# A change to a kernel

A Trainium2 kernel in Tile. Each change is traced through the code before it is run; then its result is given, and at the end why.

## The inputs

From the reference program:

~~~python
D_MODEL = 1024
BATCH = 1
SEQ = 256
DEPTH = 1
GRID_W = 64
CTX_LEN = 256
EPS = 1e-6
N_MOD = 6
D_HY = 512
HY_ORDER = 2
HY_BANDS = 16
HY_EMB = 1 + 2 * HY_BANDS
HY_FFN = 64
HY_DECAY_TARGET = 1e-2
HY_FAST_PCT = 0.3
HY_SLOW_PCT = 1.5
NA_HEADS = 8
HEAD_DIM = 64
D_NA = NA_HEADS * HEAD_DIM
WIN_ROWS = 8
WIN_COLS = 16
ROPE_THETA = 10000.0
NEG_INF = -1e30
PEER_HEADS = 8
PEER_N_KEYS = 128
PEER_N_EXPERTS = PEER_N_KEYS * PEER_N_KEYS
PEER_TOPK = 16
PEER_D_KEY = 256
PEER_D_HALF = PEER_D_KEY // 2
PEER_BLOCK = 128
COL_HY = 0
COL_Q = COL_HY + 3 * D_HY
COL_K = COL_Q + D_NA
COL_V = COL_K + D_NA
COL_G_HY = COL_V + D_NA
COL_G_NA = COL_G_HY + D_MODEL
N_PROJ = COL_G_NA + D_MODEL
DEPTH_2 = 2
N_HEADS = 8
HEAD_DIM_2 = 128
N_KV_HEADS = 2
Q_PER_KV = N_HEADS // N_KV_HEADS
ATTN_WIDTH = N_HEADS * HEAD_DIM_2
KV_WIDTH = N_KV_HEADS * HEAD_DIM_2
IDX_HEADS = 8
IDX_DIM = 64
TOPK_MAX = 256
Q_BLOCK = 128
ROPE_THETA_2 = 500000.0
ROPE_FRACTION = 4
SSD_EXPAND = 2
SSD_HEAD_DIM = 64
def setup_inputs(seed=0):
    out = dict(first_inputs(seed))
    for name, value in second_inputs(seed + 1).items():
        if name != "x":
            out[name + "_2"] = value
    return out
def setup_inputs(seed=0):
    import zlib
    import numpy as np
    out = dict(_drawn_inputs(seed))
    spreads = {}
    factors = {'q_norm_g': 5.428,
     'k_norm_g': 4.98,
     'na_rpb': 13.408,
     'ssd_conv_b_2': 4.934,
     'ssd_norm_w_2': 3.517,
     'ffn_conv_b_2': 5.364,
     'norm_final_w_2': 8.05,
     'hy_sin_freq': 3.373,
     'norm_ffn_w_2': 4.513}
    for name, (base, spread) in spreads.items():
        noise = np.random.default_rng([zlib.crc32(name.encode()), seed]).standard_normal(out[name].shape)
        drawn = base * np.exp(spread * noise) if base else spread * noise
        out[name] = jnp.asarray(drawn.astype(out[name].dtype))
    for name, factor in factors.items():
        out[name] = (out[name] * factor).astype(out[name].dtype)
    return out
~~~

## The kernel

This version passes the check below. Parts that the changes do not touch are left out, as marked.

~~~python
from contextlib import ExitStack
import numpy as np
import concourse.bass as bass
from concourse import mybir
F32 = mybir.dt.float32
F32R = mybir.dt.float32r
F16 = mybir.dt.float16
F8 = mybir.dt.float8e4
U32 = mybir.dt.uint32
I32 = mybir.dt.int32
AF = mybir.ActivationFunctionType
ALU = mybir.AluOpType
AX = mybir.AxisListType
PSUM = bass.MemoryType.PSUM
D = 1024
T = 256
KB = 8
EPS = 1e-6
NEG = -1e30
LOW = -3e38
N_ACT = 88
RING = 88
# ... lines 23 to 28 stand in the diff
    return np.ascontiguousarray(
        w.reshape(k // 128, 128, n // 128, 128).transpose(2, 1, 0, 3)
    ).reshape(n // 128, 128, k)
def _units_wide(w):
    k, n = w.shape
    return np.ascontiguousarray(
        w.reshape(2, k // 256, 128, n // 256, 256).transpose(3, 0, 2, 1, 4)
    ).reshape(n // 128, 128, k)
def _col(v):
    return v.reshape(-1, 128).T
def _consts():
    f32 = np.float32
    c = {}
    c["ident"] = np.eye(128, dtype=f32)
    c["ones"] = np.full((128, 128), 1.0 / D, f32)
    c["one1"] = np.ones((128, 128), f32)
# ... lines 45 to 53 left out
    inv = (f32(10000.0) ** (-np.arange(16, dtype=f32) / f32(16))).astype(f32)
    pos = np.where((d < 32)[:, None], (t // 64)[None, :], (t % 64)[None, :]).astype(f32)
    ang = (pos * inv[idx][:, None]).astype(f32).astype(np.float64)
    c["na_cos"] = np.cos(ang).astype(f32)
    c["na_sin"] = np.sin(ang).astype(f32)
# ... lines 59 to 65 left out
    def rope(rot, width):
        half = rot // 2
        iv = (f32(500000.0) ** (-np.arange(0, rot, 2, dtype=f32) / f32(rot))).astype(f32)
        cs = np.ones((128, T), f32)
        sn = np.zeros((128, T), f32)
        pm = np.zeros((128, 128), f32)
        for q in range(128):
            e = q % width
            if e < rot:
                a = (t.astype(f32) * iv[e % half]).astype(f32).astype(np.float64)
                cs[q] = np.cos(a)
                sn[q] = np.sin(a)
                if e < half:
                    pm[q + half, q] = -1.0
                else:
                    pm[q - half, q] = 1.0
        return cs, sn, pm
    c["a_cos"], c["a_sin"], c["a_perm"] = rope(32, 128)
    c["i_cos"], c["i_sin"], c["i_perm"] = rope(16, 64)
# ... lines 85 to 87 left out
    fw = np.stack([cw, sw], 1).astype(f32)
    c["dft"] = np.ascontiguousarray(fw.reshape(2, 128, 2, T).transpose(1, 0, 2, 3)).reshape(128, 1024)
    iw = np.stack([cw.T / T, -sw.T / T], 1).astype(f32)
    c["idft"] = np.ascontiguousarray(iw.reshape(2, 128, 2, T).transpose(1, 0, 2, 3)).reshape(128, 1024)
    tt = np.linspace(0.0, 1.0, T, dtype=f32)
    ww = (f32(2.0 * np.pi / T) * np.arange(T, dtype=f32)).astype(f32)
    bands = np.linspace(1e-4, 15.0, 16, dtype=f32)
    a = (bands[None, :] * ww[:, None]).astype(f32).astype(np.float64)
    feats = np.concatenate([tt[:, None], np.cos(a), -np.sin(a)], 1).astype(f32)
    ft = np.zeros((128, T), f32)
    ft[:33] = feats.T
    c["feats"] = ft
    deltas = np.abs(np.linspace(np.log(1e-2) / 1.5, np.log(1e-2) / 0.3, 512, dtype=f32))
    dec = np.exp((-tt[:, None] * deltas[None, :]).astype(f32).astype(np.float64)).astype(f32)
# ... lines 102 to 111 stand in the diff
    c["iota16"] = np.broadcast_to(np.arange(16, dtype=f32), (128, 16)).copy()
    return c
def _pack_consts(names):
    c = _consts()
    off, cols, n = {}, [], 0
    for k in names:
        a = c[k]
        off[k] = (n, a.shape[1])
        n += a.shape[1]
        cols.append(a)
    return np.ascontiguousarray(np.concatenate(cols, 1)), off
C0 = ["ident", "ones", "one1", "feats"]
# ... lines 124 to 131 stand in the diff
    x = np.concatenate([i["x"][0], i["ctx"][0]], 0)
    f["xc"] = np.ascontiguousarray(x.T.reshape(KB, 128, 2 * T).transpose(1, 0, 2)).reshape(128, KB * 2 * T)
    f["cc"] = np.ascontiguousarray(
        np.stack([i["c"][0], i["c_ctx"]], 1).reshape(KB, 128, 2).transpose(1, 0, 2)
    ).reshape(128, KB * 2)
    wa = i["w_ada"][0]
    f["w_ada"] = np.ascontiguousarray(wa.T).reshape(48, 128, D)
# ... lines 139 to 144 left out
    def rows(v):
        o = np.zeros((128, v.shape[1]), np.float32)
        o[: v.shape[0]] = v
        return o
    small = np.stack([i["hy_f1_b"][0], i["hy_f2_b"][0], i["hy_f3_b"][0], i["hy_sin_freq"][0]], 1)
    vec = [
# ... lines 151 to 155 left out
        ("cb", _col(i["hy_conv_b"][0])),
# ... lines 157 to 164 left out
    f["vec1"] = np.ascontiguousarray(np.concatenate([v for _, v in vec], 1))
    f["f4"] = np.ascontiguousarray(i["hy_f4_w"][0])
    f["bv"] = np.ascontiguousarray(np.tile(b[None, V0:G0], (128, 1)))
    row = np.arange(4)
    col = np.arange(64)
    cs = np.clip(col - 8, 0, 48)
    ok = (col[None, :] >= cs[:, None]) & (col[None, :] < cs[:, None] + 16)
    dr = np.arange(4)[None, :] - row[:, None] + 7
    dc = np.clip(col[None, :] - col[:, None], -15, 15) + 15
    bias = i["na_rpb"][0][:, dr[:, None, :, None], dc[None, :, None, :]]
    bias = np.where(ok[None, None, :, None, :], bias, np.float32(NEG)).astype(np.float32)
    f["rpb"] = np.ascontiguousarray(bias.reshape(16, 128, 256))
    def half(wt):
        k, n = wt.shape
        return np.ascontiguousarray(
            wt.reshape(4, 128, n // 256, 2, 128).transpose(2, 1, 3, 0, 4)
        ).reshape(n // 256, 128, 1024)
# ... lines 182 to 185 left out
    f["keys"] = np.ascontiguousarray(i["peer_keys"][0].reshape(16, 128, 128).transpose(2, 0, 1)).reshape(128, 2048)
    f["pu"] = np.ascontiguousarray(
        i["peer_u"][0].reshape(128, 128, KB, 128).transpose(0, 3, 2, 1)
    ).reshape(128, 128, 1024)
    f["pv"] = np.ascontiguousarray(i["peer_v"][0].reshape(128, 128, 1024))
    for l in range(2):
        w = i["w_in_2"][l]
        o = np.cumsum([0, 1024, 256, 256, 512, 64, 8, 2048, 3072, 32, 1024, 1024])
        seg = {n: w[:, o[j]:o[j + 1]] for j, n in enumerate(
            ["q", "k", "v", "qi", "ki", "wi", "z", "xbc", "dt", "ga", "gs"])}
        f[f"wi{l}"] = _units(np.concatenate(
            [seg["q"], seg["k"], seg["qi"], seg["ki"], seg["ki"], seg["xbc"], seg["ga"], seg["gs"]], 1))
        f[f"wn{l}"] = _units_wide(np.concatenate([seg["v"], seg["z"]], 1))
        sm = np.concatenate([seg["dt"], seg["wi"]], 1)
        f[f"ws{l}"] = np.ascontiguousarray(sm.reshape(KB, 128, 40).transpose(1, 0, 2)).reshape(128, 320)
        cw = i["ssd_conv_w_2"][l]
        fw = i["ffn_conv_w_2"][l]
        vec = [
# ... lines 204 to 207 left out
            ("cb", _col(i["ssd_conv_b_2"][l])),
# ... lines 209 to 215 left out
        f[f"vec2{l}"] = np.ascontiguousarray(np.concatenate([v for _, v in vec], 1))
        f[f"wpa{l}"] = _units(i["w_proj_attn_2"][l])
        f[f"wps{l}"] = _units(i["w_proj_ssd_2"][l])
        f[f"wo{l}"] = _units(i["w_out_2"][l])
        f[f"wu{l}"] = _units(i["ffn_w_up_2"][l])
        f[f"wd{l}"] = np.ascontiguousarray(i["ffn_w_down_2"][l].reshape(NF, 128, 1024))
    f["c0"] = _pack_consts(C0)[0]
    f["c1"] = _pack_consts(C1)[0]
# ... lines 224 to 230 stand in the diff
    for k, w in widths:
        o[k] = n
        n += w
    return o, n
V1, V1N = _offsets([("n1", 8), ("n2", 8), ("bada", 48), ("bin", 40), ("cw", 36), ("cb", 12), ("qg", 1), ("kg", 1),
                    ("skip", 8), ("hyv", 4), ("f1", 64), ("f2", 64), ("f3", 64)])
V2, V2N = _offsets([("nm", 8), ("nf", 8), ("nl", 8), ("cw", 96), ("cb", 24), ("nw", 16), ("fw", 132), ("fb", 44),
                    ("dtb", 32), ("alog", 32), ("dsk", 32)])
class Stream:
# ... lines 240 to 251 left out
    def add(self, ap, split=True, lo="v"):
        self.units.append((ap, split, lo))
    def dma_to(self, n):
        nc = self.b.nc
        while self.n_dma < min(n, len(self.units)):
            ap = self.units[self.n_dma][0]
            w = ap.shape[1]
# ... lines 259 to 261 left out
            for f in self.side.pop(self.n_dma, ()):
                f()
            self.n_dma += 1
    def split_to(self, n):
        nc = self.b.nc
        while self.n_split < min(n, len(self.units)):
            j = self.n_split
            self.n_split += 1
            ap, split, lo_eng = self.units[j]
            self.dma_to(j + 1)
            if not split:
                continue
            f = ap.shape[1]
            t = self.raw.pop(j)
            hi = self.b.wp.tile([128, 1024], F32R, tag="whi", name="whi", bufs=self.H)
            lo = self.b.wp.tile([128, 1024], F32R, tag="wlo", name="wlo", bufs=self.H)
            nc.scalar.activation(hi[:, :f], t[:, :f], AF.Copy)
            eng = nc.vector if lo_eng == "v" else nc.gpsimd
            eng.tensor_tensor(lo[:, :f], t[:, :f], hi[:, :f].bitcast(F32), op=ALU.subtract)
            self.hl[j] = (hi, lo)
    def next(self, width=128):
        j = self.pos
        self.pos += 1
        ap, split, _ = self.units[j]
        f = ap.shape[1]
        self.split_to(j + 1)
        self.dma_to(j + self.R)
        self.split_to(j + self.ahead)
        if not split:
            return self.raw.pop(j)[:, :f].rearrange("p (k n) -> p k n", n=width)
        hi, lo = self.hl.pop(j)
        return tuple(a[:, :f].rearrange("p (k n) -> p k n", n=width) for a in (hi, lo))
class Bg:
# ... lines 295 to 300 stand in the diff
        for _ in range(n):
            for g in list(self.q):
                try:
                    next(g)
                except StopIteration:
                    self.q.remove(g)
    def spend(self, us):
        self.purse = min(self.purse + us, us) if self.purse > 0 else self.purse + us
        while self.purse > 0 and self.q:
            try:
                c = next(self.q[0])
            except StopIteration:
                self.q.pop(0)
                continue
# ... lines 315 to 320 stand in the diff
def _run(gen):
    for _ in gen:
        pass
class Builder:
    def __init__(self, tc, I, out, dbg=None):
        self.tc = tc
        self.nc = tc.nc
        self.I = I
        self.out = out
        self.dbg = dbg or (lambda name, ap: None)
        self.bg = Bg()
        self.manual = False
    def mm(self, out, lhsT, rhs, start=True, stop=True):
        self.nc.tensor.matmul(out, lhsT, rhs, start=start, stop=stop)
    def mm3(self, out, w, x, kbs, first=True, last=True, ks=None):
# ... lines 336 to 339 left out
        for a, c in seq:
            for k in range(kbs):
                kx = k if ks is None else ks + k
                self.mm(out, a[:, k, :], c[:, kx, :], start=first and n == 0, stop=last and n == 3 * kbs - 1)
                n += 1
    def mm3t(self, out, ws, x, tsl):
        xhi, xlo = x
        n, k0, kn = 0, 0, sum(w[0].shape[1] for w in ws)
        for whi, wlo in ws:
            kbs = whi.shape[1]
            for a, c in ((whi, xhi), (whi, xlo), (wlo, xhi)):
                for k in range(kbs):
                    self.mm(out, c[:, k0 + k, tsl], a[:, k, :], start=n == 0, stop=n == 3 * kn - 1)
                    n += 1
            k0 += kbs
    def split(self, hi, lo, src, hi_eng="s"):
        nc = self.nc
        if hi_eng == "s":
            nc.scalar.activation(hi, src, AF.Copy)
        else:
            nc.vector.tensor_copy(hi, src)
        nc.vector.tensor_tensor(lo, src, hi.bitcast(F32), op=ALU.subtract)
    def shifted(self, hi, lo, tmp, x, mul, r, sh):
        nc = self.nc
        nc.vector.scalar_tensor_tensor(tmp, x, mul, r, op0=ALU.mult, op1=ALU.mult)
        nc.scalar.activation(hi, tmp, AF.Identity, bias=sh)
        nc.vector.scalar_tensor_tensor(lo, tmp, sh, hi.bitcast(F32), op0=ALU.add, op1=ALU.subtract)
    def rstd(self, ps, sq, r, x3):
# ... lines 368 to 370 left out
        for k in range(KB):
            self.mm(ps, self.c0("ones"), sq[:, k, :], start=k == 0, stop=k == KB - 1)
# ... lines 373 to 375 left out
    def c0(self, key):
        o = {"ident": 0, "ones": 128, "one1": 256, "feats": 384}[key]
        w = 256 if key == "feats" else 128
        return self.c0t[:, o:o + w]
    def build(self, stages=("first", "peer", "l0", "l1"), x_in=None, final=True):
        nc, tc, I = self.nc, self.tc, self.I
        with ExitStack() as ctx:
# ... lines 383 to 389 left out
            self.ident = self.c0t[:, 0:128]
            self.xT = self.gp.tile([128, KB, T], F32, name="xT", tag="xs")
# ... lines 392 to 396 left out
            else:
                nc.gpsimd.dma_start(self.c0t, I["c0"])
# ... lines 399 to 404 left out
            with tc.tile_pool(name="c3", bufs=1) as cp:
                self.cp = cp
                c3t = cp.tile([128, 1920], F32, name="c3t")
                nc.gpsimd.dma_start(c3t, I["c3"])
# ... lines 409 to 422 stand in the diff
                        self.vec2 = cp.tile([128, V2N], F32, name="vec2", tag="vec2")
                        nc.gpsimd.dma_start(self.vec2, I[f"vec2{l}"])
                        self.mixer(l)
                        self.ffn(l)
# ... lines 427 to 430 left out
    def add_units(self, stages):
        I, st = self.I, self.st
        if "first" in stages:
            for n in range(8):
                st.add(I["w_adak"][n], split=False)
                st.add(I["w_ada"][n], split=False)
            late = list(range(16, 48))
# ... lines 438 to 440 left out
            for n, u in enumerate(main):
                st.add(u)
                if n >= 4 and late:
                    st.add(I["w_ada"][late.pop(0)], split=False)
            assert not late
# ... lines 446 to 455 left out
                st.add(I["pu"][n])
            for s in self.peer_order():
                st.add(I["pu"][s[1]] if s[0] == "u" else I["pv"][s[1]])
        for l in range(2):
# ... lines 460 to 472 stand in the diff
                st.add(w[n])
            for n in range(8):
                st.add(I[f"wpa{l}"][n])
            for n in range(8):
# ... lines 477 to 487 left out
    def peer_order(self):
        seq, u = [], N_ACT
        for v in range(128):
            while u < 128 and u < min(RING + v, N_ACT + (3 * v + 3) // 2):
                seq.append(("u", u))
                u += 1
            seq.append(("v", v))
        return seq
    def first_block(self):
        nc, tc, I, st, bg = self.nc, self.tc, self.I, self.st, self.bg
        v1 = lambda k, j=0: self.vec1[:, V1[k] + j:V1[k] + j + 1]
        with ExitStack() as ctx:
# ... lines 500 to 518 left out
            dp = ctx.enter_context(tc.tile_pool(name="fd", bufs=1))
            def pacc(n=T):
                return ps.tile([128, n], F32, tag="acc", name="acc", bufs=2)
            cs = dp.tile([128, KB, 2], F32, name="cs")
# ... lines 523 to 530 left out
            sync(cs, I["cc"].rearrange("p (k t) -> p k t", t=2))
# ... lines 532 to 543 left out
                    a = ps.tile([128, 512], F32, tag=("acc", "hy")[j], name="crb", bufs=2)
# ... lines 545 to 551 left out
                sq = dp.tile([128, KB, T], F32, tag="vn", name="sq")
# ... lines 553 to 594 left out
            bg.drain()
            self.dbg("hx", hxh)
            qr = dp.tile([128, 4, T], F32, name="qr")
            vn = dp.tile([128, 4, 512], F32, name="vn", tag="vn")
# ... lines 599 to 615 left out
            for n in range(2):
                ws = [self.nxt(256), self.nxt(256)]
# ... lines 618 to 623 left out
            bg.drain()
# ... lines 625 to 634 left out
            bg.drain()
# ... lines 636 to 665 left out
    def ada_row(self, n, cols):
        w = self.st.next(D)[:, 0, :]
        for j in range(cols):
            self.nc.vector.tensor_tensor_reduce(
                out=self.junk, in0=w, in1=self.cr[j], scale=1.0,
                scalar=self.vec1[:, V1["bada"] + n:V1["bada"] + n + 1], op0=ALU.mult, op1=ALU.add,
                accum_out=self.mod[:, n, j:j + 1])
    def filters(self, dp, ps, c1, f4, kf, v1):
# ... lines 674 to 695 left out
        for o in range(2):
            hd = dp.tile([128, 2, 2, 512], F32, name="hd", tag="yf")
# ... lines 698 to 732 left out
    def hyena(self, dp, ps, c1, hz, kf, yhh, yhl, v1):
# ... lines 734 to 736 left out
        for o in range(2):
# ... lines 738 to 745 left out
            for ft in range(2):
# ... lines 747 to 754 left out
                kr, ki = kf[:, o, ft, 0, :], kf[:, o, ft, 1, :]
# ... lines 756 to 780 left out
        nc.scalar.activation(dst, a, AF.Identity, scale=gain, bias=gbias)
# ... lines 782 to 810 left out
    def na_attn(self, dp, ps, qr, kall, vn, ny):
        nc, I = self.nc, self.I
        on = dp.tile([128, 2, 512], F32, name="on", tag="on")
        for hp in range(4):
            for qt in range(2):
# ... lines 816 to 827 left out
                for e in range(2):
                    a = sc[e]
                    s = dp.tile([128, 512], F32, tag="s", name="s", bufs=2)
                    mx = dp.tile([128, 5], F32, tag="mx", name="mx", bufs=4)
# ... lines 832 to 841 left out
                for e in range(2):
                    s, mx = pr[e]
# ... lines 844 to 865 left out
    def peer(self):
        nc, tc, I, st, bg = self.nc, self.tc, self.I, self.st, self.bg
        with ExitStack() as ctx:
# ... lines 869 to 887 left out
            def up(i):
                a = pb.tile([128, T], F32, tag="acc", name="acc", bufs=2)
# ... lines 890 to 919 left out
            with tc.tile_pool(name="pps", bufs=1, space=PSUM) as ps:
# ... lines 921 to 962 left out
                    a = pb.tile([128, T], F32, tag="acc", name="acc", bufs=2)
# ... lines 964 to 980 left out
            with tc.tile_pool(name="pps2", bufs=1, space=PSUM) as ps:
# ... lines 982 to 987 left out
                for kind, i in order:
# ... lines 989 to 1007 left out
                    bg.spend(PACE)
                self.xT = self.gp.tile([128, KB, T], F32, name="xT2", tag="xs")
# ... lines 1010 to 1014 left out
                self.dbg("x2", self.xT)
    def v2(self, k, j=0):
        return self.vec2[:, V2[k] + j:V2[k] + j + 1]
    def normed(self, pool, ps, hh, hl, wkey, scratch):
        nc = self.nc
        r = pool.tile([128, T], F32, tag="rst", name="rst")
        self.rstd(ps.tile([128, T], F32, tag="aux", name="nrm"), scratch, r, self.xT)
        for k in range(KB):
            hn = scratch[:, k, :]
            nc.vector.scalar_tensor_tensor(hn, self.xT[:, k, :], self.v2(wkey, k), r, op0=ALU.mult, op1=ALU.mult)
            self.split(hh[:, k, :], hl[:, k, :], hn)
    def causal_conv(self, pool, a, slot, taps, w, nb, wkey, bkey, n, tag):
        nc = self.nc
        z = self.zp[:, slot, :]
        nc.scalar.activation(z[:, 4:], a, AF.Copy)
        c = pool.tile([128, T], F32, tag=tag, name=tag, bufs=2)
        nc.scalar.activation(c, a, AF.Identity, scale=self.v2(wkey, (taps - 1) * nb + n), bias=self.v2(bkey, n))
        for j in range(taps - 1):
            s0 = 4 - (taps - 1) + j
            nc.vector.scalar_tensor_tensor(c, z[:, s0:s0 + T], self.v2(wkey, j * nb + n), c, op0=ALU.mult, op1=ALU.add)
        return c
    def mixer(self, l):
        nc, tc, I, st, bg, c3 = self.nc, self.tc, self.I, self.st, self.bg, self.c3
        with ExitStack() as ctx:
            mp = ctx.enter_context(tc.tile_pool(name=f"mx{l}", bufs=1))
# ... lines 1040 to 1042 left out
            zs = mp.tile([128, 2, 2048], F32, name="zs")
            self.normed(mp, ps, hh, hl, "nm", zs[:, 0, :].rearrange("p (k t) -> p k t", t=T))
            h = (hh, hl)
            qT = mp.tile([128, 8, T], F32, name="qT", tag="qT")
            kT = mp.tile([128, 2, T], F32, name="kT")
            qi = mp.tile([128, 5, T], F32, name="qi", tag="qi")
            vn = mp.tile([128, 2, 256], F32, name="vn")
            dtw = mp.tile([128, 2, 40], F32, name="dtw")
            aT = [mp.tile([128, 8, T], F32R, name=f"aT{j}") for j in range(2)]
            bc = mp.tile([128, 8, T], F32, name="bc", tag="bc")
            xs = [mp.tile([128, 2, 512], F32, name=f"xs{g}", tag=f"xs{g}") for g in range(4)]
            xd = [None] * 4
            def acc(n=T):
                return ps.tile([128, n], F32, tag="acc", name="acc", bufs=2)
            def rope(t2, cos, sin, perm, rows):
                n = t2.shape[1]
                a = ps.tile([128, n, T], F32, tag="aux", name="rot")[:rows]
                for j in range(n):
                    self.mm(a[:, j, :], perm[:rows, :rows], t2[:rows, j, :])
                rt = mp.tile([128, 2, T], F32, tag="rt", name="rt")[:rows, :n]
                bcst = lambda x: x[:rows, None, :].to_broadcast([rows, n, T])
                nc.vector.tensor_tensor(rt, bcst(sin), a, op=ALU.mult)
# ... lines 1065 to 1112 stand in the diff
                    nc.vector.scalar_tensor_tensor(bc[:, n - 16, :], th, 1.0, c, op0=ALU.add, op1=ALU.mult)
                else:
                    xst = mp.tile([128, T], F32, tag="xst", name="xst", bufs=2)
                    nc.vector.scalar_tensor_tensor(xst, th, 1.0, c, op0=ALU.add, op1=ALU.mult)
                    def tr(xst=xst, n=n):
                        tp = ps.tile([128, 2, 128], F32, tag="tp", name="tp")
                        for tt in range(2):
# ... lines 1120 to 1135 stand in the diff
                    for tt in range(2):
                        a = acc()
                        self.mm3t(a, ws, h, slice(tt * 128, tt * 128 + 128))
# ... lines 1139 to 1159 stand in the diff
                a = acc()
                for half in range(2):
                    w = st.next()
                    i = 0
                    for p, q in ((0, 0), (0, 1), (1, 0)):
                        for k in range(8):
                            kk = half * 8 + k
                            self.mm(a, w[p][:, k, :], yT[kk // 4][q][:, kk % 4, :], start=half == 0 and i == 0,
# ... lines 1168 to 1170 left out
                nc.vector.tensor_tensor(gs[:, n, :], gs[:, n, :], ga[:, n, :], op=ALU.add)
                self.split(mh[:, n, :], ml[:, n, :], gs[:, n, :])
            for n in range(8):
                a = acc()
                self.mm3(a, st.next(), (mh, ml), KB)
# ... lines 1176 to 1193 stand in the diff
                rl = mp.tile([128, 2, T], F32, tag="rt", name="rl")
                for e in range(2):
                    nc.scalar.activation(rl[:, e, :kr], a[e], AF.Relu)
                for e in range(2):
                    hd = hp * 2 + e
# ... lines 1199 to 1214 stand in the diff
                qs = slice(qt * 128, qt * 128 + 128)
# ... lines 1216 to 1239 stand in the diff
        e, s, q = (mp.tile([128, 64], F32, name=f"sp{j}", tag=f"sp{j}") for j in range(3))
# ... lines 1241 to 1284 stand in the diff
            hs = slice(g * 8, g * 8 + 8)
            for tt in range(2):
# ... lines 1287 to 1294 stand in the diff
            def out(hd, m):
                c = slice((hd % 8) * 64, (hd % 8) * 64 + 64)
                self.mm(yp[0][:, c], m[:, 0:128], xd[g][:, 0, c])
# ... lines 1298 to 1327 stand in the diff
            for lt in range(2):
                x = xs[g][:, lt]
                z = zs[:, lt, g * 512:(g + 1) * 512]
                nc.vector.tensor_tensor(
                    x.rearrange("p (h q) -> p h q", q=64), x.rearrange("p (h q) -> p h q", q=64),
                    na[:, g * 8:g * 8 + 8, None].to_broadcast([128, 8, 64]), op=ALU.mult)
# ... lines 1334 to 1340 stand in the diff
            nc.vector.tensor_scalar_mul(ss, ss, 0.5)
# ... lines 1342 to 1348 stand in the diff
            for c in range(4):
                tp = B([128, 2, 128], "ty")
                for lt in range(2):
                    nc.tensor.transpose(tp[:, lt, :], zs[:, lt, g * 512 + c * 128:g * 512 + (c + 1) * 128], self.ident)
                t2 = tp.rearrange("p a t -> p (a t)")
# ... lines 1354 to 1360 stand in the diff
        with ExitStack() as ctx:
            mp = ctx.enter_context(tc.tile_pool(name=f"ff{l}", bufs=1))
            ps = ctx.enter_context(tc.tile_pool(name=f"fps{l}", bufs=1, space=PSUM))
            hh = mp.tile([128, KB, T], F32R, name="hh")
# ... lines 1365 to 1369 left out
            def down(i):
                w = st.next()
                bh, bl = mm_.pop(i)
# ... lines 1373 to 1380 left out
            for n in range(NF):
                cs = []
                for half in range(2):
                    a = ps.tile([128, T], F32, tag="acc", name="acc", bufs=3)
                    self.mm3(a, st.next(), (hh, hl), KB)
                    cs.append(self.causal_conv(mp, a, (n % 2) * 2 + half, 3, None, 44, "fw", "fb", half * NF + n, f"fc{half}"))
                nc.scalar.activation(cs[0], cs[0], AF.Silu)
                nc.vector.tensor_tensor(cs[0], cs[0], cs[1], op=ALU.mult)
                bh = mp.tile([128, T], F32R, tag="bh", name="bh", bufs=4)
                bl = mp.tile([128, T], F32R, tag="bl", name="bl", bufs=4)
                self.split(bh, bl, cs[0])
# ... lines 1392 to 1398 left out
            self.dbg(f"xf{l}", self.xT)
    def final(self):
        nc, tc = self.nc, self.tc
        with tc.tile_pool(name="fin", bufs=1) as fp, tc.tile_pool(name="fnp", bufs=1, space=PSUM) as ps:
# ... lines 1403 to 1410 left out
class Tables:
# ... lines 1412 to 1431 left out
        self.sel = q(1024).rearrange("p (t q n) -> p t q n", t=2, q=4)
# ... lines 1433 to 1446 left out
        for tt in range(2):
# ... lines 1448 to 1451 left out
    def topk(self):
        nc, sel, cand = self.nc, self.sel, self.cand
        best, pos = self.best, self.pos
        for tt in range(2):
# ... lines 1456 to 1484 left out
        for tt in range(2):
# ... lines 1486 to 1505 left out
        nc.vector.tensor_reduce(sm, ex, axis=AX.X, op=ALU.add)
# ... lines 1507 to 1531 left out
~~~

## The check

Each version is built for the chip and then run in the instruction-level simulator with its race detector on. The run must end, and the outputs must be finite and agree with the reference within bounds. A version can fail by a data race, a semaphore race, a deadlock, NaN or inf, wrong values, a read of memory that it has not written, or a refusal by the build. The simulator fills memory that was never written with NaN and refuses most reads of bytes that still belong to an earlier tile. Tile gives a tile its slot at its first write; tiles of one tag take their slots in the order in which the code first writes them, while other ready work may be reordered; a deadlock over slots is found when the kernel is built.

## Change 1, to the kernel above

~~~diff
--- before.py
+++ after.py
@@ -23,6 +23,10 @@
 PACE = 1.4
 CHUNKS = ((0, 32), (32, 88), (88, 128))
 FFN = 2816
+MIX = []
+for _n in range(12):
+    MIX += [("x", (list(range(31, 39)) + list(range(15, 31)))[2 * _n + _j]) for _j in range(2)]
+    MIX += [("q", _n)] if _n < 10 else [("v", 0), ("v", 1)] if _n == 11 else []
 NF = FFN // 128
 def _units(w):
     k, n = w.shape
@@ -102,10 +106,7 @@
     c["decay"] = np.ascontiguousarray(dec.reshape(2, 128, 512).transpose(1, 0, 2)).reshape(128, 1024)
     m = np.arange(T)
     up = (m[:, None] <= m[None, :]).astype(f32)
-    c["upper"] = np.ascontiguousarray(up.reshape(2, 128, T).transpose(1, 0, 2)).reshape(128, 512)
-    st = (m[:128, None] > m[None, :128]).astype(f32)
-    c["strict"] = st
-    c["causal"] = np.ascontiguousarray(up.T.reshape(2, 128, T).transpose(1, 0, 2)).reshape(128, 512)
+    c["upper"] = up[:128, :128]
     nm = np.where(up.T > 0, 0.0, NEG).astype(f32)
     c["negmask"] = np.ascontiguousarray(nm.reshape(2, 128, T).transpose(1, 0, 2)).reshape(128, 512)
     c["iota"] = np.broadcast_to(np.arange(128, dtype=f32), (128, 128)).copy()
@@ -124,8 +125,7 @@
 C1 = ["na_cos", "na_sin", "na_perm", "idft", "blk"]
 CD = ["decay", "dft"]
 C2 = ["iota", "iota16"]
-C3 = ["a_cos", "a_sin", "a_perm", "i_cos", "i_sin", "i_perm", "strict", "negmask"]
-C4 = ["upper"]
+C3 = ["a_cos", "a_sin", "a_perm", "i_cos", "i_sin", "i_perm", "upper", "negmask"]
 HY0, Q0, K0, V0, G0 = 0, 1536, 2048, 2560, 3072
 def _pack(i):
     f = {}
@@ -224,7 +224,6 @@
     f["cd"] = _pack_consts(CD)[0]
     f["c2"] = _pack_consts(C2)[0]
     f["c3"] = _pack_consts(C3)[0]
-    f["c4"] = _pack_consts(C4)[0]
     return f
 def _offsets(widths):
     o, n = {}, 0
@@ -295,6 +294,7 @@
     def __init__(self):
         self.q = []
         self.purse = 0.0
+        self.rotate = False
     def add(self, gen):
         self.q.append(gen)
     def step(self, n=1):
@@ -315,6 +315,8 @@
             if c is None:
                 break
             self.purse -= c
+            if self.rotate:
+                self.q.append(self.q.pop(0))
     def drain(self):
         while self.q:
             self.step()
@@ -409,14 +411,12 @@
                 self.c3 = {}
                 o = 0
                 for k, w in (("a_cos", 256), ("a_sin", 256), ("a_perm", 128), ("i_cos", 256), ("i_sin", 256),
-                             ("i_perm", 128), ("strict", 128), ("negmask", 512)):
+                             ("i_perm", 128), ("upper", 128), ("negmask", 512)):
                     self.c3[k] = c3t[:, o:o + w]
                     o += w
-                self.upper = cp.tile([128, 2, T], F32R, name="upper")
+                self.identr = cp.tile([32, 32], F32R, name="identr")
+                nc.vector.tensor_copy(self.identr, self.ident[0:32, 0:32])
                 self.zp = cp.tile([128, 4, T + 4], F32, name="zp")
-                zf = self.zp.rearrange("p a t -> p (a t)")[:, 0:512]
-                nc.gpsimd.dma_start(zf, I["c4"])
-                nc.vector.tensor_copy(self.upper, zf.rearrange("p (a t) -> p a t", a=2))
                 nc.vector.memset(self.zp[:, :, 0:4], 0.0)
                 for l in range(2):
                     if f"l{l}" in stages:
@@ -460,13 +460,11 @@
             if f"l{l}" not in stages:
                 continue
             w = I[f"wi{l}"]
-            for n in range(15):
+            for n in range(10, 15):
                 st.add(w[n])
             st.add(I[f"ws{l}"])
-            for n in range(2):
-                st.add(I[f"wn{l}"][n])
-            for n in list(range(31, 39)) + list(range(15, 31)):
-                st.add(w[n])
+            for kind, n in MIX:
+                st.add(I[f"wn{l}"][n] if kind == "v" else w[n])
             for n in range(2, 18):
                 st.add(I[f"wn{l}"][n])
             for n in range(39, 55):
@@ -1065,48 +1063,56 @@
                 nc.vector.tensor_tensor(t2[:rows], t2[:rows], bcst(cos), op=ALU.mult)
                 nc.vector.tensor_tensor(t2[:rows], t2[:rows], rt, op=ALU.add)
             late = []
-            for n in range(15):
+            def flush(keep=0):
+                while len(late) > keep:
+                    late.pop(0)()
+            ra = (c3["a_cos"], c3["a_sin"], c3["a_perm"], 32)
+            ri = (c3["i_cos"], c3["i_sin"], c3["i_perm"], 128)
+            for n in range(5):
                 a = acc()
                 self.mm3(a, st.next(), h, KB)
-                for f in late:
-                    f()
-                late = []
-                if n < 8:
-                    dst = qT[:, n, :]
-                elif n < 10:
-                    dst = kT[:, n - 8, :]
-                else:
-                    dst = qi[:, n - 10, :]
-                nc.scalar.activation(dst, a, AF.Copy)
-                ra = (c3["a_cos"], c3["a_sin"], c3["a_perm"], 32)
-                ri = (c3["i_cos"], c3["i_sin"], c3["i_perm"], 128)
-                if n < 8 and n % 2:
-                    late.append(lambda n=n: rope(qT[:, n - 1:n + 1, :], *ra))
-                elif n == 9:
-                    late.append(lambda: rope(kT, *ra))
-                elif n in (11, 13):
-                    late.append(lambda n=n: rope(qi[:, n - 11:n - 9, :], *ri))
-                elif n == 14:
+                flush()
+                nc.scalar.activation(qi[:, n, :], a, AF.Copy)
+                if n in (1, 3):
+                    late.append(lambda n=n: rope(qi[:, n - 1:n + 1, :], *ri))
+                elif n == 4:
                     late.append(lambda: rope(qi[:, 4:5, :], *ri))
             w = st.next(40)
             a = ps.tile([128, 2, 40], F32, tag="acc", name="acc", bufs=2)
             for tt in range(2):
                 self.mm3t(a[:, tt, :], [w], h, slice(tt * 128, tt * 128 + 128))
             nc.scalar.activation(dtw, a, AF.Copy)
-            for f in late:
-                f()
-            ws = [st.next(256), st.next(256)]
-            for tt in range(2):
-                a = acc()
-                self.mm3t(a, ws, h, slice(tt * 128, tt * 128 + 128))
-                nc.scalar.activation(vn[:, tt, :], a, AF.Copy)
-            self.dbg(f"qT{l}", qT)
+            flush()
             self.dbg(f"qi{l}", qi)
-            bg.add(self.dsa(mp, ps, l, qT, kT, qi, vn, dtw, aT))
-            for m, n in enumerate(list(range(16, 24)) + list(range(16))):
+            sd = {}
+            masks = []
+            bg.rotate = True
+            bg.add(self.dsa_index(mp, ps, qi, dtw, masks))
+            bg.add(self.ssd_decay(mp, ps, dtw, sd))
+            m = 0
+            for kind, n in MIX:
+                if kind == "v":
+                    if n == 0:
+                        continue
+                    ws = [st.next(256), st.next(256)]
+                    for tt in range(2):
+                        a = acc()
+                        self.mm3t(a, ws, h, slice(tt * 128, tt * 128 + 128))
+                        nc.scalar.activation(vn[:, tt, :], a, AF.Copy)
+                    continue
                 a = acc()
                 self.mm3(a, st.next(), h, KB)
+                flush(1)
+                if kind == "q":
+                    dst = qT[:, n, :] if n < 8 else kT[:, n - 8, :]
+                    nc.scalar.activation(dst, a, AF.Copy)
+                    if n % 2:
+                        late.append(lambda n=n: rope(qT[:, n - 1:n + 1, :] if n < 8 else kT, *ra))
+                    bg.spend(1.3)
+                    continue
+                n -= 15
                 c = self.causal_conv(mp, a, m % 4, 4, None, 24, "cw", "cb", n, "cv")
+                m += 1
                 th = mp.tile([128, T], F32, tag="th", name="th", bufs=2)
                 nc.scalar.activation(th, c, AF.Tanh, scale=0.5)
                 if n >= 16:
@@ -1120,16 +1126,15 @@
                             nc.tensor.transpose(tp[:, tt, :], xst[:, tt * 128:(tt + 1) * 128], self.ident)
                         nc.scalar.activation(xs[n // 4][:, :, (n % 4) * 128:(n % 4 + 1) * 128], tp, AF.Copy)
                     late.append(tr)
-                    if len(late) > 1:
-                        late.pop(0)()
-                bg.step(2)
-            for f in late:
-                f()
-            late = []
+                bg.spend(0.2)
+            flush()
+            self.dbg(f"qT{l}", qT)
             self.dbg(f"bc{l}", bc)
             bg.drain()
             yT = [None] * 4
-            bg.add(self.ssd(mp, ps, l, dtw, bc, xs, xd, zs, yT))
+            self.zready = 0
+            bg.add(self.dsa(mp, ps, l, qT, kT, masks, vn, aT))
+            bg.add(self.ssd(mp, ps, l, sd, bc, xs, xd, zs, yT))
             for g in range(4):
                 for u in range(2):
                     ws = [st.next(256), st.next(256)]
@@ -1139,21 +1144,25 @@
                         zsl = zs[:, tt, g * 512 + u * 256:g * 512 + u * 256 + 256]
                         nc.scalar.activation(zsl, a, AF.Tanh, scale=0.5)
                         nc.vector.scalar_tensor_tensor(zsl, zsl, 1.0, a, op0=ALU.add, op1=ALU.mult)
-                    bg.step(2)
-                self.zready = g + 1
+                        if u == 1 and tt == 1:
+                            self.zready = g + 1
+                        bg.spend(1.1)
+            while not self.adone:
+                bg.spend(1.0)
             ga = mp.tile([128, 8, T], F32, name="ga")
             gs = mp.tile([128, 8, T], F32, name="gs", tag="qT")
             for n in range(16):
                 a = acc()
                 self.mm3(a, st.next(), h, KB)
                 nc.scalar.activation((ga if n < 8 else gs)[:, n % 8, :], a, AF.Tanh, scale=0.5)
-                bg.step(2)
+                bg.spend(1.4)
             for n in range(8):
                 a = acc()
                 self.mm3(a, st.next(), aT, KB)
                 nc.vector.scalar_tensor_tensor(ga[:, n, :], ga[:, n, :], 1.0, a, op0=ALU.add, op1=ALU.mult)
-                bg.step(2)
+                bg.spend(1.1)
             bg.drain()
+            bg.rotate = False
             mh = mp.tile([128, KB, T], F32R, name="mh", tag="hh")
             ml = mp.tile([128, KB, T], F32R, name="ml", tag="hl")
             for n in range(8):
@@ -1176,18 +1185,16 @@
                 nc.vector.scalar_tensor_tensor(
                     self.xT[:, n, :], a, 0.5, self.xT[:, n, :], op0=ALU.mult, op1=ALU.add)
             self.dbg(f"xm{l}", self.xT)
-    def dsa(self, mp, ps, l, qT, kT, qi, vn, dtw, aT):
+    def dsa_index(self, mp, ps, qi, dtw, masks):
         nc, c3 = self.nc, self.c3
         neg = c3["negmask"].rearrange("p (a t) -> p a t", a=2)
-        B = lambda shape, name: ps.tile(shape, F32, tag="bg", name=name, bufs=2)
-        masks = []
         for qt in range(2):
             kr = 128 * (qt + 1)
             qs = slice(qt * 128, qt * 128 + 128)
             sc = mp.tile([128, T], F32, name=f"sc{qt}")[:, :kr]
             masks.append(sc)
             for hp in range(4):
-                a = [B([128, T], "ix")[:, :kr] for _ in range(2)]
+                a = [ps.tile([128, T], F32, tag="bg", name="ix", bufs=2)[:, :kr] for _ in range(2)]
                 for e in range(2):
                     p = slice(e * 64, e * 64 + 64)
                     self.mm(a[e], qi[p, hp, qs], qi[p, 4, :kr])
@@ -1199,16 +1206,19 @@
                     nc.vector.scalar_tensor_tensor(
                         sc, rl[:, e, :kr], dtw[:, qt, 32 + hd:33 + hd], neg[:, qt, :kr] if hd == 0 else sc,
                         op0=ALU.mult, op1=ALU.add)
-                yield
+                yield 0.4
             m8 = mp.tile([128, 8], F32, tag="m8", name="m8", bufs=2)
             for rnd in range(8):
                 nc.vector.max(m8, sc)
                 nc.vector.match_replace(sc, m8, sc, LOW)
-                if rnd % 2:
-                    yield
+                yield 0.4 + 0.2 * qt
             nc.vector.tensor_scalar(sc, sc, -2e38, NEG, op0=ALU.is_ge, op1=ALU.mult)
             nc.vector.tensor_tensor(sc, sc, neg[:, qt, :kr], op=ALU.add)
-            yield
+            yield 0.5
+    def dsa(self, mp, ps, l, qT, kT, masks, vn, aT):
+        nc = self.nc
+        B = lambda shape, name: ps.tile(shape, F32, tag="bg", name=name, bufs=2)
+        self.adone = False
         for hd in range(8):
             for qt in range(2):
                 kr = 128 * (qt + 1)
@@ -1216,24 +1226,26 @@
                 a = B([128, T], "lg")[:, :kr]
                 self.mm(a, qT[:, hd, qs], kT[:, hd // 4, :kr])
                 p = mp.tile([128, T], F32, tag="pp", name="pp", bufs=2)[:, :kr]
-                nc.vector.scalar_tensor_tensor(p, a, float(128 ** -0.5), masks[qt], op0=ALU.mult, op1=ALU.add)
                 mx = mp.tile([128, 2], F32, tag="mx", name="mx", bufs=2)
-                nc.vector.tensor_reduce(mx[:, 0:1], p, axis=AX.X, op=ALU.max, negate=True)
+                nc.vector.tensor_tensor_reduce(out=p, in0=a, in1=masks[qt], scale=float(128 ** -0.5), scalar=LOW,
+                                               op0=ALU.add, op1=ALU.max, accum_out=mx[:, 0:1])
+                nc.vector.tensor_scalar_mul(mx[:, 0:1], mx[:, 0:1], -1.0)
                 nc.scalar.activation(p, p, AF.Exp, bias=mx[:, 0:1], accum_out=mx[:, 1:2])
                 nc.vector.reciprocal(mx[:, 1:2], mx[:, 1:2])
                 nc.vector.tensor_scalar_mul(p, p, mx[:, 1:2])
-                yield
+                yield 0.4
                 tp = B([128, 2, 128], "tpp")
                 for k in range(qt + 1):
                     nc.tensor.transpose(tp[:, k, :], p[:, k * 128:(k + 1) * 128], self.ident)
                 pt = mp.tile([128, 2, 128], F32, tag="pt", name="pt", bufs=2)
                 nc.scalar.activation(pt[:, :qt + 1], tp[:, :qt + 1], AF.Copy)
-                yield
+                yield 0.1
                 o = B([128, 128], "pv")
                 for k in range(qt + 1):
                     self.mm(o, vn[:, k, (hd // 4) * 128:(hd // 4 + 1) * 128], pt[:, k, :], start=k == 0, stop=k == qt)
                 self.split(aT[0][:, hd, qs], aT[1][:, hd, qs], o)
-                yield
+                yield 0.1
+        self.adone = True
         self.dbg(f"aT{l}", aT[0])
     def softplus(self, mp, x):
         nc = self.nc
@@ -1241,44 +1253,69 @@
         nc.vector.tensor_scalar(e, x, -1.0, None, op0=ALU.mult)
         nc.vector.tensor_tensor(e, e, x, op=ALU.min)
         nc.scalar.activation(e, e, AF.Exp)
+        yield
         nc.vector.tensor_scalar_add(s, e, 2.0)
         nc.vector.reciprocal(s, s)
         nc.vector.tensor_tensor(s, s, e, op=ALU.mult)
         nc.vector.tensor_tensor(e, s, s, op=ALU.mult)
         nc.vector.tensor_scalar_mul(q, e, 2.0 / 19)
+        yield
         for k in (17, 15, 13, 11, 9, 7, 5, 3):
+            if k in (13, 7):
+                yield
             nc.vector.scalar_tensor_tensor(q, q, 2.0 / k, e, op0=ALU.add, op1=ALU.mult)
         nc.vector.scalar_tensor_tensor(q, q, 2.0, s, op0=ALU.add, op1=ALU.mult)
         nc.vector.scalar_tensor_tensor(x, x, 0.0, q, op0=ALU.max, op1=ALU.add)
-    def ssd(self, mp, ps, l, dtw, bc, xs, xd, zs, yT):
+    def ssd_decay(self, mp, ps, dtw, sd):
         nc, c3 = self.nc, self.c3
         B = lambda shape, name: ps.tile(shape, F32, tag="bg", name=name, bufs=2)
         vrow = lambda k: self.vec2[:, V2[k]:V2[k] + 32]
-        dt = mp.tile([128, 2, 32], F32, name="dt")
+        b2 = lambda x: x[:, None, :].to_broadcast([128, 2, 32])
+        dt = sd["dt"] = mp.tile([128, 2, 32], F32, name="dt")
+        na = sd["na"] = mp.tile([128, 32], F32, name="na")
+        nb = sd["nb"] = mp.tile([128, 3, 32], F32, name="nb")
         adt = mp.tile([128, 2, 32], F32, name="adt")
-        ah = mp.tile([128, 2, 32], F32R, name="ah")
-        al = mp.tile([128, 2, 32], F32R, name="al")
-        na = mp.tile([128, 32], F32, name="na")
-        b2 = lambda x: x[:, None, :].to_broadcast([128, 2, 32])
+        csh = sd["csh"] = mp.tile([32, T], F32R, name="csh")
+        csl = sd["csl"] = mp.tile([32, T], F32R, name="csl")
         nc.vector.tensor_tensor(dt, dtw[:, :, 0:32], b2(vrow("dtb")), op=ALU.add)
-        self.softplus(mp, dt.rearrange("p a h -> p (a h)"))
+        yield 0.2
+        for _ in self.softplus(mp, dt.rearrange("p a h -> p (a h)")):
+            yield 0.5
         nc.scalar.activation(na, vrow("alog"), AF.Exp)
         nc.vector.scalar_tensor_tensor(adt, dt, -1.0, b2(na), op0=ALU.mult, op1=ALU.mult)
-        nc.vector.tensor_copy(ah, adt)
-        nc.vector.tensor_tensor(al, adt, ah.bitcast(F32), op=ALU.subtract)
         nc.vector.tensor_scalar_mul(dt, dt, 0.5)
         nc.vector.tensor_scalar_mul(na, vrow("dsk"), 0.5)
-        yield
-        up = self.upper.bitcast(F32)
+        yield 0.5
+        up = c3["upper"]
+        cs = B([32, T], "cs")
+        for tt in range(2):
+            self.mm(cs[:, tt * 128:(tt + 1) * 128], adt[:, tt, :], up)
+        csf = mp.tile([32, T], F32, name="csf")
+        nc.scalar.activation(csf, cs, AF.Copy)
+        self.split(csh, csl, csf)
+        yield 0.3
+        co = B([128, 3, 32], "co")
+        for tt in range(2):
+            nc.tensor.transpose(co[:, tt, :], csf[:, tt * 128:(tt + 1) * 128], self.ident[0:32, 0:32])
+        self.mm(co[:, 2, :], self.c0("one1"), adt[:, 0, :])
+        nc.vector.tensor_scalar_mul(nb[:, 0:2, :], co[:, 0:2, :], -1.0)
+        nc.vector.tensor_tensor(nb[:, 2, :], co[:, 2, :], nb[:, 0, :], op=ALU.add)
+        yield 0.5
+    def ssd(self, mp, ps, l, sd, bc, xs, xd, zs, yT):
+        nc, c3 = self.nc, self.c3
+        B = lambda shape, name: ps.tile(shape, F32, tag="bg", name=name, bufs=2)
+        dt, na, nb, csh, csl = (sd[k] for k in ("dt", "na", "nb", "csh", "csl"))
+        up = c3["upper"]
         cb = mp.tile([128, 4, 384], F32, name="cb")
         for g in range(4):
             a = B([128, 384], "cbp")
             self.mm(a[:, 0:256], bc[:, g, 0:128], bc[:, 4 + g, :])
             self.mm(a[:, 256:384], bc[:, g, 128:256], bc[:, 4 + g, 128:256])
-            nc.vector.scalar_tensor_tensor(cb[:, g, 0:256], a[:, 0:256], 0.25, up[:, 0, :], op0=ALU.mult, op1=ALU.mult)
-            nc.vector.scalar_tensor_tensor(
-                cb[:, g, 256:384], a[:, 256:384], 0.25, up[:, 0, 0:128], op0=ALU.mult, op1=ALU.mult)
-            yield
+            for j in (0, 2):
+                nc.vector.scalar_tensor_tensor(
+                    cb[:, g, j * 128:(j + 1) * 128], a[:, j * 128:(j + 1) * 128], 0.25, up, op0=ALU.mult, op1=ALU.mult)
+            nc.scalar.activation(cb[:, g, 128:256], a[:, 128:256], AF.Copy, scale=0.25)
+            yield 0.1
         xa = mp.tile([128, 2, 2, 512], F32, name="xa", tag="bc")
         for g in range(4):
             xd[g] = xa[:, g] if g < 2 else mp.tile([128, 2, 512], F32, name=f"xd{g}", tag=f"xd{g}")
@@ -1287,8 +1324,7 @@
                 nc.vector.tensor_tensor(
                     xd[g][:, tt].rearrange("p (h q) -> p h q", q=64), xs[g][:, tt].rearrange("p (h q) -> p h q", q=64),
                     dt[:, tt, hs, None].to_broadcast([128, 8, 64]), op=ALU.mult)
-            yield
-        st0 = c3["strict"]
+            yield 1.2
         for g in range(4):
             yp = [ps.tile([128, 512], F32, tag=f"y{lt}", name=f"y{lt}") for lt in range(2)]
             prev = None
@@ -1298,30 +1334,24 @@
                 self.mm(yp[1][:, c], m[:, 128:256], xd[g][:, 0, c], start=True, stop=False)
                 self.mm(yp[1][:, c], m[:, 256:384], xd[g][:, 1, c], start=False, stop=True)
             for hd in range(g * 8, g * 8 + 8):
-                sa = mp.tile([128, 2, 2, 128], F32R, tag="sa", name="sa", bufs=2)
-                for q, src in ((0, ah), (1, al)):
-                    for tt in range(2):
-                        nc.vector.tensor_scalar_mul(sa[:, q, tt, :], st0, src[:, tt, hd:hd + 1].bitcast(F32))
-                sg = B([128, 512], "sg")
-                for q, src in ((0, ah), (1, al)):
-                    self.mm(sg[:, 0:256], sa[:, q, 0, :], self.upper[:, 0, :], start=q == 0, stop=False)
-                for q, src in ((0, ah), (1, al)):
-                    self.mm(sg[:, 0:256], src[:, 1, hd:hd + 1].to_broadcast([128, 128]), self.upper[:, 1, :],
-                            start=False, stop=q == 1)
-                for q, src in ((0, ah), (1, al)):
-                    self.mm(sg[:, 256:512], sa[:, q, 1, :], self.upper[:, 1, :], start=q == 0, stop=q == 1)
+                sg = B([128, T], "sg")
+                sel = self.identr[:, hd:hd + 1].to_broadcast([32, 128])
+                self.mm(sg, sel, csh, start=True, stop=False)
+                self.mm(sg, sel, csl, start=False, stop=True)
                 m = mp.tile([128, 384], F32, tag="me", name="me", bufs=2)
-                nc.scalar.activation(m[:, 0:256], sg[:, 0:256], AF.Exp)
-                nc.scalar.activation(m[:, 256:384], sg[:, 384:512], AF.Exp)
+                for j, (c0, col) in enumerate(((0, 0), (128, 2), (128, 1))):
+                    nc.scalar.activation(
+                        m[:, j * 128:(j + 1) * 128], sg[:, c0:c0 + 128], AF.Abs, bias=nb[:, col, hd:hd + 1])
+                nc.scalar.activation(m, m, AF.Exp, scale=-1.0)
                 nc.vector.tensor_tensor(m, m, cb[:, g, :], op=ALU.mult)
                 if prev is not None:
                     out(*prev)
                 prev = (hd, m)
-                yield
+                yield 0.1
             out(*prev)
-            yield
+            yield 0.3
             while self.zready <= g:
-                yield
+                yield 0.3
             ss = mp.tile([128, 2], F32, tag="ss", name="ss", bufs=2)
             yT[g] = []
             yn = []
@@ -1334,7 +1364,7 @@
                 nc.vector.tensor_tensor(x, x, yp[lt], op=ALU.add)
                 nc.vector.tensor_tensor(z, z, x, op=ALU.mult)
                 nc.scalar.activation(x, z, AF.Square, scale=0.5, accum_out=ss[:, lt:lt + 1])
-                yield
+                yield 1.8
             nc.vector.tensor_scalar(ss, ss, 1.0 / 512, EPS, op0=ALU.mult, op1=ALU.add)
             nc.scalar.activation(ss, ss, AF.Sqrt)
             nc.vector.reciprocal(ss, ss)
@@ -1342,7 +1372,7 @@
             for lt in range(2):
                 z = zs[:, lt, g * 512:(g + 1) * 512]
                 nc.vector.tensor_scalar_mul(z, z, ss[:, lt:lt + 1])
-            yield
+            yield 0.3
             yh = mp.tile([128, 4, T], F32R, name="yh", tag=f"xs{g}")
             yl = mp.tile([128, 4, T], F32R, name="yl", tag=("qi", "bc", "xd2", "xd3")[g])
             yT[g] = (yh, yl)
@@ -1354,7 +1384,7 @@
                 w = self.v2("nw", g * 4 + c)
                 nc.scalar.activation(yh[:, c, :], t2, AF.Copy, scale=w)
                 nc.vector.scalar_tensor_tensor(yl[:, c, :], t2, w, yh[:, c, :].bitcast(F32), op0=ALU.mult, op1=ALU.subtract)
-                yield
+                yield 0.3
         self.dbg(f"zs{l}", zs)
     def ffn(self, l):
         nc, tc, I, st = self.nc, self.tc, self.I, self.st
~~~

### Trace

Step 1. Hunks in order.
- `MIX`: module-level unit order of 24 "x", 10 "q" and 2 "v" entries.
- `c["upper"]` becomes [128,128]; "strict", "causal" and C4/c4 go; C3 carries "upper" in the place of "strict".
- `Bg` gains `rotate`; `spend` moves the head generator to the tail after each step.
- Build: `self.upper` goes, `identr` [32,32] F32R arrives, and the c4 load through `zp` goes.
- `add_units`: wi 10..14, ws, MIX, then wn 2..17 as before.
- Mixer: qi first, then `flush`, two background generators during MIX, and spend amounts instead of `step(2)`.
- `dsa` is split into `dsa_index` and `dsa`; the row maximum is fused into `tensor_tensor_reduce`.
- `softplus` becomes a generator; `ssd_decay` is new with `csh`, `csl`, `csf`, `nb`; `ssd` builds its decay matrix with a selector matmul, Abs and Exp.

Step 2. Does the order of consumption equal the order of the stream? Widths give q units 0-7, k 8-9, qi 10-13, ki 14, xbc 15-38, gates 39-54. The stream has 5 + 1 + 36 = 42 units before wn 2; the old one had 15 + 1 + 2 + 24 = 42, so later unit indices keep their places. First MIX entries are x31, x32, q0; at `_n` = 4 they are x39-free values, list indices 8 and 9, hence x15, x16, q4; at `_n` = 10 two x and nothing else; at `_n` = 11 x29, x30, v0, v1. The mixer skips v0 without `next` and takes two wide units at v1. Both sides walk the same list.

Step 3. Index meaning. `n -= 15` maps 31..38 to 16..23 and 15..30 to 0..15, the old sequence. `m` counts only x entries, so slot `m % 4` is as before. Rope on q fires at odd n: 1, 3, 5, 7 take `qT[:, n - 1:n + 1, :]`, and 9 takes `kT`. For qi, n = 1 gives 0:2, n = 3 gives 2:4, n = 4 gives 4:5. The `flush()` after `dtw` runs the last one before `dsa_index` is queued.

Step 4. Can delayed `tr` closures exhaust `xst` (bufs=2)? `flush(1)` precedes each new `xst` write and leaves at most one closure, so at most one older `xst` is unread. With the new one that makes two. A rope entry between only makes an older `tr` pop sooner. The final `flush()` runs all before `bg.drain()` and before `dsa` or `ssd` are added.

Step 5. `zp` no longer receives a full load. Is any byte read unwritten? `memset(self.zp[:, :, 0:4])` covers columns 0-3, and `z[:, 4:]` is written in the same `causal_conv` before the taps. Taps read from s0 = 1, 2, 3 for T columns, ending at T + 3 at most. All written.

Step 6. C3 width: 256+256+128+256+256+128+128+512 = 1920, matching `c3t`. `up[:128, :128]` is m <= n. `identr` is copied from `self.ident`, which is loaded earlier. Space falls: 2048 B, `ah`/`al` 512 B and `sa` 4096 B leave; 3 × 1024 + 384 + 128 B arrive.

Step 7. Decay arithmetic. `cs[:, tt]` = adtᵀ · up, [32,128] per half: the inclusive sum c_tt[t] within the half. `csh + csl` reproduces `csf`. `sel` is column hd of the identity broadcast to [32,128], so both matmuls give sg[s, t] = c[hd, t] on every partition; K is 32 on both operands. `co[:, tt]` is the [32,128] slice transposed to [128,32], with a 32×32 identity. `co[:, 2]` is the total of half 0. So nb0 = -c0[s], nb1 = -c1[s], nb2 = total0 - c0[s].

Block 0 uses sg 0:128 with nb0: c0[t] - c0[s]. Block 1 uses 128:256 with nb2: c1[t] + total0 - c0[s]. Block 2 uses 128:256 with nb1. These are the intervals s+1..t of the old strict·upper product, and the block order is what `out` reads. Since adt is negative, each is at most 0 for t >= s, so exp(-|v|) = exp(v). For t < s the Abs keeps the value at most 1, and `cb` is zero there through `up` for j in (0, 2). The middle block needs no mask and gets 0.25 by the Copy scale. No overflow is met.

Question: does subtraction of cumulative sums lose too much? The error is about one fp32 rounding of the running sum, small against an exponent; tolerance is not printed. A small risk remains.

Step 8. Order inside `ssd_decay`: `adt` uses `na` = exp(alog) and full `dt`; only then is `dt` halved and `na` overwritten with 0.5·dsk. `softplus` now yields, but it is iterated fully by the `for` before those lines. Nothing else printed uses its `sp` tiles.

Step 9. PSUM. `cs`, `co`, `ix`, `lg`, `tpp`, `pv`, `cbp`, `sg`, `ty` share tag "bg" with 2 slots. Each is written and last read between two yields, so no generator holds a slot across a rotation; `ix` takes two and frees both in its own step. In `co` a later start clears written-bits of the bank, not the data, as the Trainium skill's PSUM page says, and nothing accumulates afterwards on the transposed columns. In `sg` the two matmuls are adjacent, start then stop, in one region. `nb` reads take one PSUM input each, which the VectorE rule allows.

Step 10. The fused maximum: in0 is PSUM, in1 SBUF. Does it matter whether the scale applies before or after the add? The mask is 0 where kept and at most -1e30 elsewhere; scaling by 0.088 leaves 0 and about -9e28, and the exponentials of -1e30 and -9e28 are both zero. Every causal row has one kept entry, so the maximum is finite and above `LOW`. The result is negated before use as bias.

Step 11. Activation tables: the ScalarE page lists abs among the fillers in every set, so Abs between Exp calls needs no wrong-set read.

Step 12. Control. Could `adone` be unread or stale? `dsa` is queue head at the z loop; 16 spends of 1.1 start it, and it sets `self.adone = False`, clearing layer 0's True. `while not self.adone` ends, because each spend advances and ssd's wait is lifted: `zready` is 4 by then. `zready = g + 1` comes after the last z write at u = 1, tt = 1. `gs` on tag "qT" is first written after `dsa` ends, hence after the last qT read; `aT` is complete before its matmuls.

Step 13. `yl` tags: "qi" was last read in `dsa_index`, drained; "bc" passes from `bc` to `xa` to `yl` in code order; `me` holds `prev` and the current tile, two slots.

Step 14. No fault was found. The riskiest new access is the `sg`/`nb` decay path, closed by `c0, col in enumerate(((0, 0), (128, 2), (128, 1)))` matching the blocks of `out`; residual risk is rounding and the exact operand form of `tensor_tensor_reduce`. Forecast: a pass.

Verdict before the run: it passes the check (chance of passing: 88 in 100).

### Result

The version passed the check.

## Why change 1 passed

A near version produced NaN or inf:

~~~text
NonfiniteError: dt.float32@sg_17104_set+128:[[256, 128], [1, 128]]_acted has 4 nonfinite elements, 0.0244140625%
~~~

From that version to this one:

~~~diff
--- before.py
+++ after.py
@@ -27,5 +27,5 @@
 for _n in range(12):
     MIX += [("x", (list(range(31, 39)) + list(range(15, 31)))[2 * _n + _j]) for _j in range(2)]
-    MIX += [("v", _n - 10) if _n >= 10 else ("q", _n)]
+    MIX += [("q", _n)] if _n < 10 else [("v", 0), ("v", 1)] if _n == 11 else []
 NF = FFN // 128
 def _units(w):
@@ -1291,9 +1291,12 @@
         for tt in range(2):
             self.mm(cs[:, tt * 128:(tt + 1) * 128], adt[:, tt, :], up)
+        csf = mp.tile([32, T], F32, name="csf")
+        nc.scalar.activation(csf, cs, AF.Copy)
+        self.split(csh, csl, csf)
+        yield 0.3
         co = B([128, 3, 32], "co")
         for tt in range(2):
-            self.mm(co[:, tt, :], up, adt[:, tt, :])
+            nc.tensor.transpose(co[:, tt, :], csf[:, tt * 128:(tt + 1) * 128], self.ident[0:32, 0:32])
         self.mm(co[:, 2, :], self.c0("one1"), adt[:, 0, :])
-        self.split(csh, csl, cs)
         nc.vector.tensor_scalar_mul(nb[:, 0:2, :], co[:, 0:2, :], -1.0)
         nc.vector.tensor_tensor(nb[:, 2, :], co[:, 2, :], nb[:, 0, :], op=ALU.add)
@@ -1339,6 +1342,7 @@
                 for j, (c0, col) in enumerate(((0, 0), (128, 2), (128, 1))):
                     nc.scalar.activation(
-                        m[:, j * 128:(j + 1) * 128], sg[:, c0:c0 + 128], AF.Exp, bias=nb[:, col, hd:hd + 1])
-                nc.vector.scalar_tensor_tensor(m, m, 1.0, cb[:, g, :], op0=ALU.min, op1=ALU.mult)
+                        m[:, j * 128:(j + 1) * 128], sg[:, c0:c0 + 128], AF.Abs, bias=nb[:, col, hd:hd + 1])
+                nc.scalar.activation(m, m, AF.Exp, scale=-1.0)
+                nc.vector.tensor_tensor(m, m, cb[:, g, :], op=ALU.mult)
                 if prev is not None:
                     out(*prev)
~~~

The exposed place is the decay block built from `sg` and `nb`. Its exponent is `c[t] - c[s]`: at most 0 for t >= s, but positive for t < s, which lies below the diagonal of a block with rows s and columns t. The triangular factor in `cb` comes only after the Exp.

The near version ran `AF.Exp` on `sg[:, c0:c0 + 128]` with bias `nb[:, col, hd:hd + 1]` and clipped afterwards with `op0=ALU.min`. The message names the `sg` slice at +128, 128 by 128, with 4 nonfinite elements: 4/16384 is 0.0244140625%. Two blocks read that slice. Column 2 adds half 0's total and stays at or below 0, so the block with column 1 is likely the one, at entries with s > t. The later clip would have turned inf into 1.0, but the checker objects to a nonfinite value on the way. The rule comes from the message and the code's arithmetic.

Here `AF.Abs` followed by `AF.Exp` with `scale=-1.0` gives `exp(-|v|)`. That equals `exp(v)` where v <= 0 and cannot exceed 1 elsewhere; `cb` then zeroes the entries with t < s in blocks 0 and 2. The Trainium skill's ScalarE page lists abs in every table set, so Abs needs no set of its own. What the near version would give on a chip was not run.

The trace in hindsight. Step 7 decided it: it traced all three blocks, saw that Abs, the line separating this version from the near one, bounds the entries with t < s by 1, and placed the mask in `cb`, which both versions share. Two are loosely worded: in step 5 the old load filled only 512 of the 1040 columns of `zp`, and in step 12 a `spend` steps no generator while the purse is still at or below 0, though repeated spends do. The recounts agree: 42 stream units before and after, 1920 columns in `c3t`, and 16 spends in the z loop. The result settles for the simulator the open doubts of steps 7 and 14: rounding of the subtracted sums against an unprinted tolerance, and the operand form of `tensor_tensor_reduce`, which rested on a guess.

To carry over. When a masked exponential is rebuilt from differences of cumulative sums, check the exponent's sign in the masked entries before the Exp: a clip or zero mask applied afterwards does not stop inf on the way.
